# A change to a kernel

A Trainium2 kernel in raw Bass. Each change is traced through the code before it is run; then its result is given, and at the end why.

## The inputs

From the reference program:

~~~python
D_MODEL = 1024
BATCH = 1
SEQ = 256
DEPTH = 1
HEAD_DIM = 64
BLK = 128
NEG_INF = -1e30
SWA_WINDOW = 128
A_Q_HEADS = 4
A_KV_HEADS = 2
A_GROUP = A_Q_HEADS // A_KV_HEADS
A_COLS = (A_Q_HEADS + 2 * A_KV_HEADS) * HEAD_DIM
DILATED_PAIRS = ((128, 1), (512, 4), (2048, 16))
B_N_GROUPS = len(DILATED_PAIRS)
B_HEADS_PER_GROUP = 4
B_HEADS = B_N_GROUPS * B_HEADS_PER_GROUP
B_COLS = 3 * B_HEADS * HEAD_DIM
SEQ_ALIGN = BLK * max(d for _, d in DILATED_PAIRS)
C_HEADS = 8
C_NOPE = 64
C_ROPE = 32
C_V = 64
Q_LORA = 256
KV_LORA = 128
ROPE_THETA = 10000.0
C_COLS = Q_LORA + KV_LORA + C_ROPE
N_IN = A_COLS + B_COLS + C_COLS
D_MIX = A_Q_HEADS * HEAD_DIM + B_HEADS_PER_GROUP * HEAD_DIM + C_HEADS * C_V
N_BUCKETS = 32
MAX_DISTANCE = 2048
N_BIAS_HEADS = A_Q_HEADS + B_HEADS
N_GROUPS = 4
EXPERTS_PER_GROUP = 8
N_EXPERTS = N_GROUPS * EXPERTS_PER_GROUP
TOP_K = 2
D_EXPERT = 256
ROW_BLK = 256
DEEPNORM_ALPHA = (2 * DEPTH) ** 0.25
DEEPNORM_BETA = (8 * DEPTH) ** -0.25
def setup_inputs(seed=0):
    out = dict(first_inputs(seed))
    for name, value in second_inputs(seed + 1).items():
        if name != "x":
            out[name + "_2"] = value
    return out
def setup_inputs(seed=0):
    import zlib
    import numpy as np
    out = dict(_drawn_inputs(seed))
    spreads = {}
    factors = {'sinks': 7.357,
     'rel_bias': 2.99,
     'mla_q_norm': 4.641,
     'b_route_group': 4.45,
     'gqa_q_norm_2': 8.0,
     'gqa_k_norm_2': 8.0,
     'mem_norm_2': 8.0,
     'diff_lambda_2': 2.882,
     'diff_subln_2': 8.0,
     'b_route_expert': 2.982}
    for name, (base, spread) in spreads.items():
        noise = np.random.default_rng([zlib.crc32(name.encode()), seed]).standard_normal(out[name].shape)
        drawn = base * np.exp(spread * noise) if base else spread * noise
        out[name] = __import__('jax').numpy.asarray(drawn.astype(out[name].dtype))
    for name, factor in factors.items():
        out[name] = (out[name] * factor).astype(out[name].dtype)
    return out
~~~

## The kernel

This version passes the check below. Parts that the changes do not touch are left out, as marked.

~~~python
import math
from contextlib import ExitStack
import numpy as np
import concourse.bass as bass
from concourse import mybir
F32 = mybir.dt.float32
BF16 = mybir.dt.bfloat16
F32R = mybir.dt.float32r
I32 = mybir.dt.int32
ALU = mybir.AluOpType
ACT = mybir.ActivationFunctionType
X = mybir.AxisListType.X
# ... lines 13 to 15 left out
KC = D // P
# ... lines 17 to 22 left out
A_HEADS, B_HEADS, B_GROUPS, C_HEADS = 4, 4, 3, 8
# ... lines 24 to 27 left out
A_COLS, B_COLS = 512, 2304
# ... lines 29 to 33 left out
DE = 256
# ... lines 35 to 37 left out
PLACES = P // AT_ONCE
BUNCHES = EXPERTS // AT_ONCE
# ... lines 40 to 48 left out
_WIDTHS = [("ident", P), ("causal", P), ("cos_c", 2 * HALF), ("sin_c", 2 * HALF), ("swap", P), ("headsum", P),
           ("before", P), ("cos_lin", T), ("sin_lin", T), ("cos_ax", T), ("sin_ax", T), ("places", T), ("first32", EXPERTS), ("round_from", (ROUNDS - 1) * BUNCHES)]
CONST = {}
# ... lines 52 to 58 left out
def constants():
# ... lines 60 to 80 left out
    c["places"] = np.broadcast_to(t[None, :], (P, T))
# ... lines 82 to 94 left out
    for g, dil in enumerate(DILATIONS):
        at = A_HEADS + g * B_HEADS
        seen[at:at + B_HEADS] = (dist >= 0) & (dist % dil == 0) & (dist // dil <= P)
# ... lines 98 to 112 left out
FIRST_LOADS = EARLY + ((2, K_C), (3, X_T), (4, 9), (5, 10), (16, TILES_MID), (17, BIAS_HIGH), (18, BIAS_LOW),
# ... lines 114 to 120 left out
def expert_slots():
    at = [k for _, k in sorted(FIRST_LOADS)]
    free = [k for k in at if k not in ONCE]
    for i in range(len(at), PER_BUNCH * BUNCHES):
# ... lines 125 to 133 left out
        at.append(k)
        free.remove(at[-1])
        free.append(at[-1])
    return at
# ... lines 138 to 159 left out
def schedule():
# ... lines 161 to 182 left out
    for l in range(LAYERS):
# ... lines 184 to 193 left out
        steps = ([("D", l, h) for h in range(D_HEADS)] + [("G", l, h) for h in range(G_HEADS)]
                 + [("M", l, h) for h in range(M_HEADS)])
        tiles = [[6, 7], [8, 15], [16, 12], [13], [14], [17, 9], [18], [20], [19], [10], [22], [11], [21], [23], [], []]
        before, behind = ([[] for _ in range(len(steps) + 2)] for _ in range(2))
# ... lines 198 to 214 left out
    return turns
TURNS = schedule()
JOBS = [job for jobs, _ in TURNS for job in jobs if job[0] != "swap"]
ROPES = [job[1:] for jobs, _ in TURNS for job in jobs if job[0] == "swap"]
JOB = {job: n for n, job in enumerate(JOBS)}
BY_DVE = [job[0] in TAKEN_BY_DVE for job in JOBS]
def taken(n):
    return sum(BY_DVE[m] == BY_DVE[n] for m in range(n + 1))
STEPS = [s for _, s in TURNS if isinstance(s, tuple)]
STEP = {s: n for n, s in enumerate(STEPS)}
S_JOBS = {"A": 1, "B": 3, "C": 1, "D": 2, "G": 1, "M": 1}
T_JOBS = {"A": 1, "B": 3, "C": 1, "D": 1, "G": 1, "M": 1}
def s_first(step):
    return sum(S_JOBS[s[0]] for s in STEPS[:step])
def t_first(step):
    return sum(T_JOBS[s[0]] for s in STEPS[:step])
def opens(step):
    return STEPS[step] in (("A", 0, 0), ("D", 0, 0), ("D", 1, 0))
def outputs_together():
    groups = []
    for n, (kind, l, h) in enumerate(STEPS):
        if kind != "B" and h % 2:
            groups[-1].append(n)
        else:
            groups.append([n])
    return groups
OUTS = outputs_together()
OUT_OF = {n: g for g, steps in enumerate(OUTS) for n in steps}
LAST_OUT_1 = OUT_OF[STEP[("B", 0, B_HEADS - 1)]] + 1
def due_out(step):
    last = step - 2
    return OUT_OF[last] if not opens(step) and not opens(step - 1) and OUTS[OUT_OF[last]][-1] == last else None
LONG = ("tile1", "bv", "tile2", "mv")
# ... lines 248 to 254 stand in the diff
    first = s_first(LATER)
    return n % 3 if n < first else (n - first) % 4
S_BEFORE = {n: max((m for m in range(n) if s_at(m) == s_at(n)), default=None) for n in range(len(S_OWNER))}
def t_at(n):
    return 3 + n % 2 if n < t_first(LATER) else 4
def item_of(job):
    kind = job[0]
    if kind == "cnat":
        return ["c_q", "c_kv"]
    if kind == "tile1":
        n = job[1]
        return ["a_q"] if n < 2 else ["a_kv"] if n < 4 else [f"b_q{(n - 4) // 2}"] if n < 10 else [f"b_k{(n - 10) // 2}"]
    if kind == "bv":
        return [f"b_v{job[1]}"]
    if kind == "y1":
        return [f"w_out{job[1]}"]
    if kind in ("mk", "mv"):
        return [f"mem_{kind[1]}{job[1]}"]
    if kind == "tile2":
        return [f"in{job[1]}_{job[2] // 2}"]
    if kind == "y2":
        return [f"out{job[1]}_{job[2]}"]
    return []
LAST_JOB = {}
for _n, _job in enumerate(JOBS):
    for _name in item_of(_job):
        LAST_JOB[_name] = _n
UNITS = 6
A_Q_TILES = (("tile1", 0), ("tile1", 1))
OF_TILES, OF_ITEMS = ("tile1", "tile2"), ("bv", "y1", "y2")
SPLITS = []
for _job in JOBS:
# ... lines 287 to 294 left out
    what = SPLITS[split]
    return [JOB[what]] if what[0] in OF_TILES else [JOB[what + (tt,)] for tt in range(2)]
def freed_by(split):
    before = [UNIT_OWNER[u - UNITS] for u, owner in enumerate(UNIT_OWNER) if owner == split and u >= UNITS]
# ... lines 299 to 326 left out
MIX_LAST = [[("C", 0, C_HEADS - 1), ("B", 0, 1), ("B", 0, B_HEADS - 1)]] + [
    [("D", l, 3), ("G", l, 3), ("M", l, M_HEADS - 3), ("M", l, M_HEADS - 1)] for l in range(LAYERS)]
# ... lines 329 to 331 left out
def build(nc, ins, out):
    ctx = ExitStack()
    with ctx:
# ... lines 335 to 366 left out
        psum = ctx.enter_context(nc.psum_tensor("psum", [P, 8, 512], F32))
        def bank(n):
            return psum[:, n, :]
# ... lines 370 to 376 left out
        ident, swap, headsum, before = c_("ident"), c_("swap"), c_("headsum"), c_("before")
# ... lines 378 to 432 left out
        gate_e = tiles[:, 768:1024]
        hidden = tiles[:, 1024:1280]
        hiddenT = tiles[:, 1280:1536].rearrange("p (k s) -> p k s", k=2)
        y_e = v_nat[:, 0:1024]
        gathered2 = [q_c[:, 1024 * m:1024 * m + 1024].rearrange("p (k s) -> p k s", k=KC) for m in range(2)]
# ... lines 438 to 474 left out
        cosined = [router_w[:, 0:T], c_("places")]
# ... lines 476 to 526 left out
        placed, gathered_ready, gathered_out = sem("placed"), sem("gathered_ready"), sem("gathered_out")
        back_ready, back_out = sem("back_ready"), sem("back_out")
        gu_half = sem("gu_half")
        gu_ready, gate_exped, hidden_done = sem("gu_ready"), sem("gate_exped"), sem("hidden_done")
# ... lines 531 to 534 left out
        last_half, last_gu, last_gate = sem("last_half"), sem("last_gu"), sem("last_gate")
        last_hidden, last_hT, last_hT_out = sem("last_hidden"), sem("last_hT"), sem("last_hT_out")
# ... lines 537 to 547 left out
        act_chain, dve_chain, moe_chain = sem("act_chain"), sem("dve_chain"), sem("moe_chain")
# ... lines 549 to 560 left out
        def _(sp):
            def source(name):
# ... lines 563 to 573 left out
                if name[:2] == "b_":
                    at = A_COLS + 768 * "qkv".index(name[2]) + 256 * int(name[3])
                    return k_rows(w_in, at, at + 256)
# ... lines 577 to 579 left out
                if name[:4] == "mem_":
                    at = 256 * "kv".index(name[4])
                    return k_rows(ins["w_mem_kv_2"][int(name[5])], at, at + 256)
# ... lines 583 to 596 left out
            def expert_done(n):
                b, j = divmod(n - FIRST_EXPERT, PER_BUNCH)
                if b == BUNCHES - 1:
                    return (last_half, 1) if j < GATE_UP // 2 else (last_gu, 1) if j < GATE_UP else (last_y, 2)
                if j < GATE_UP // 2:
                    return gu_half, b + 1
                return (gu_ready, b + 1) if j < GATE_UP else (y_ready, 2 * b + 2)
# ... lines 604 to 629 left out
            def load_expert(n):
# ... lines 631 to 634 left out
                if b == 0 and j < GATE_UP:
                    half = j // AT_ONCE
                    for m, name in enumerate(("w_expert_gate", "w_expert_up")):
                        w = ins[name][0, e].rearrange("(p k) n -> p k n", p=P)
                        sp.dma_start(to[:, SLOT // 2 * m:SLOT // 2 * m + SLOT // 2].rearrange("p (k n) -> p k n", n=DE),
# ... lines 640 to 715 left out
        def _(pool):
            def small_loads():
                def vec(at, n, src):
                    pool.dma_start(vec_rows[at:at + n, 0:src.shape[1]], src).then_inc(vec_in, 16)
# ... lines 720 to 727 left out
                for at, name in ((35, "diff_subln_2"), (37, "gqa_q_norm_2"), (39, "gqa_k_norm_2")):
                    for j in range(2):
                        pool.dma_start(vec_rows[at:at + 2, HD * j:HD * j + HD], ins[name]).then_inc(vec_in, 16)
# ... lines 731 to 753 left out
            pool.wait_ge(gu_ready, 2)
# ... lines 755 to 770 left out
        def _(pe):
            def arrived(name):
                pe.wait_ge(loaded[slot_of(ITEM[name])], all_loaded(ITEM[name]))
            def product(dst, left, right, first, last):
                pe.matmul(dst, left[0], right[0], start=first, stop=False)
                pe.matmul(dst, left[0], right[1], start=False, stop=False)
                return pe.matmul(dst, left[1], right[0], start=False, stop=last)
# ... lines 778 to 786 left out
            def natural_product(dst, job, low, order, waits, first=True, last=True):
# ... lines 788 to 790 left out
                for k in order:
                    if k in waits:
                        pe.wait_ge(mix_lows, waits[k])
                    mm = product(dst[:, 0:COLS], (a_high3[:, k, own], low[:, k, own]), [a[:, k, :] for a in w],
                                 first and k == order[0], last and k == order[-1])
# ... lines 796 to 802 left out
            def output_ahead(job, chunks):
# ... lines 804 to 810 left out
                natural_product(bank(6 + n % 2), job, mix_low3, chunks, waits, first=chunks[0] == 0, last=False)
# ... lines 812 to 826 left out
            def run(job, j):
# ... lines 828 to 851 left out
                elif kind == "cnat":
                    tt = job[1]
                    from_act(("xt", tt, 1))
                    if tt == 0:
                        busy_with(mixT[:, 0:T], BUSY_FIRST[1])
# ... lines 857 to 945 left out
                elif kind == "rank":
                    pe.wait_ge(const_late_in, 16)
                    keep_busy(BUSY_CHOICE)
# ... lines 949 to 986 left out
            def run_scores(step):
# ... lines 988 to 1027 left out
                elif kind == "D":
                    if h % 2 == 0:
                        pe.wait_ge(roped, max(rope_nth(l, h // 2), rope_nth(l, 3 + h // 2)))
                        banks = [s_bank(n + m) for m in range(4)]
                        for tt in range(2):
                            for m in range(4):
                                q, k = (tile3[32 * m:32 * m + 32, at + h // 2, :] for at in (0, 3))
# ... lines 1035 to 1056 left out
            def run_turn(step):
# ... lines 1058 to 1060 left out
                for m in range(T_JOBS[kind]):
# ... lines 1062 to 1067 left out
                    if kind in "AC":
                        at = [0, P, 2 * P]
                    elif kind == "B":
                        at = [P * m, 3 * P + T * m, 3 * P + T * m + P]
                    else:
                        at = [0, T, P, T + P]
                    for c, a in enumerate(at):
                        mm = pe.transpose(dst[:, P * c:P * c + P], pr[:, a:a + P], ident)
                    mm.then_inc(turned, 1)
            def run_out(group):
# ... lines 1078 to 1106 left out
                for m in range(T_JOBS[kind]):
                    last = m == T_JOBS[kind] - 1
                    pe.wait_ge(turned_out, t_first(steps[-1]) + m + 1)
                    for tt in range(2):
                        for step in steps:
# ... lines 1112 to 1118 left out
                            elif kind in "ABC":
                                mm = pe.matmul(o[:, P:T], v, pt[:, T:T + P], start=False, stop=last)
                            else:
                                mm = pe.matmul(o, v, pt[:, T:2 * T], start=False, stop=last)
                mm.then_inc(o_ready, 1)
            def keep_busy(n, at=4):
                for _ in range(n):
                    pe.matmul(bank(at)[:, 0:T], ident, c_("places"), start=True, stop=True)
            def busy_with(a, n):
                for _ in range(n):
                    pe.matmul(bank(4)[:, 0:T], a[:, 0:P], a, start=True, stop=True)
            def gather_half(b, half):
                dst = bank(4 + half)
                for c in range(4):
                    k = 4 * half + c
                    for tt in range(2):
                        mm = pe.matmul(dst[:, P * c:P * c + P], x4[:, tt, k, :], places2[:, tt, :],
                                       start=(tt == 0), stop=(tt == 1))
                mm.then_inc(gathered_ready, 1)
            def turn_weighed():
                for tt in range(2):
                    mm = pe.transpose(bank(7)[:, P * tt:P * tt + P], weighed2[:, tt, :], ident)
                mm.then_inc(back_ready, 1)
            def gather(b):
                for half in range(2):
                    gather_half(b, half)
                turn_weighed()
            def turn_hidden(dst, done):
                for k in range(2):
                    mm = pe.transpose(dst[:, P * k:P * k + P],
                                      hidden.rearrange("p (q k) -> p k q", k=2)[:, k, :], ident)
                mm.then_inc(done, 1)
            def add_back(back, last=False):
                for tt in range(2):
                    for half in range(2):
                        mm = pe.matmul(bank(2 * tt + half), back[:, P * tt:P * tt + P],
                                       y_e[:, 512 * half:512 * half + 512], start=False, stop=last,
                                       skip_group_check=True)
                    if last:
                        mm.then_inc(moe_done, 1)
                if not last:
                    mm.then_inc(summed, 1)
            def gate_up(b, half):
                items = [bunch_item(b, AT_ONCE * half + e) for e in range(AT_ONCE)]
                for n in items:
                    pe.wait_ge(loaded[slot_of(n)], all_loaded(n))
                for k in range(4 * half, 4 * half + 4) if b == 0 else range(KC):
                    if k % 4 == 0:
                        pe.wait_ge(gathered_out, 2 * b + 1 + k // 4)
                    for e, n in enumerate(items):
                        places = slice(PLACES * e, PLACES * e + PLACES)
                        if b == 0:
                            w = expert_slot(n).rearrange("p (m k n) -> p m k n", m=2, k=4)[:, :, k % 4, :]
                            mm = pe.matmul(bank(6)[places, :], gathered2[0][:, k, places], w,
                                           start=(k == 0), stop=(k == KC - 1))
                        else:
                            mm = pe.matmul(bank(6)[places, DE * half:DE * half + DE], gathered2[b % 2][:, k, places],
                                           expert_slot(n)[:, DE * k:DE * k + DE], start=(k == 0), stop=(k == KC - 1))
                done = (last_half, last_gu) if b == BUNCHES - 1 else (gu_half, gu_ready)
                mm.then_inc(done[half], 1)
            def down(b):
                items = [bunch_item(b, GATE_UP + e) for e in range(AT_ONCE)]
                for n in items:
                    pe.wait_ge(loaded[slot_of(n)], all_loaded(n))
                for half in range(2):
                    for k in range(2):
                        for e, n in enumerate(items):
                            a = D * k + 512 * half
                            mm = pe.matmul(bank((7, 5)[half])[PLACES * e:PLACES * e + PLACES, :],
                                           hiddenT[:, k, PLACES * e:PLACES * e + PLACES],
                                           expert_slot(n)[:, a:a + 512], start=(k == 0), stop=(k == 1))
                    mm.then_inc(y_ready, 1)
            def last_down():
                items = [bunch_item(BUNCHES - 1, GATE_UP + e) for e in range(AT_ONCE)]
                for n in items[:2]:
                    pe.wait_ge(loaded[slot_of(n)], all_loaded(n))
                for i in range(2):
                    pe.wait_ge(top_rows_in[i], 16)
                for k in range(2):
                    if k:
                        for n in items[2:]:
                            pe.wait_ge(loaded[slot_of(n)], all_loaded(n))
                    for half in range(2):
                        for e, n in enumerate(items):
                            a = D * k + 512 * half
                            mm = pe.matmul(bank((7, 5)[half])[PLACES * e:PLACES * e + PLACES, :],
                                           hiddenT[:, k, PLACES * e:PLACES * e + PLACES],
                                           expert_slot(n)[:, a:a + 512], start=(k == 0), stop=(k == 1),
                                           skip_group_check=True)
                        if k:
                            mm.then_inc(last_y, 1)
            def turn_memory(k):
                pe.wait_ge(mem_scaled, 2)
                turn4(bank(4), mem4, k).then_inc(mem_turned, 1)
            def norm_rows(c):
                for q in range(4):
                    at = 57 + 4 * c + q
                    mm = pe.matmul(bank(4)[:, P * q:P * q + P], vecs[:, at:at + 1].to_broadcast([P, P]), ident,
                                   start=True, stop=True)
                mm.then_inc(rows_made, 1)
            def more_bunch(n):
# ... lines 1220 to 1223 left out
                for e in range(AT_ONCE):
                    pe.wait_ge(more_in, n * (32 * AT_ONCE) + 32 * (e + 1))
                    for part, w in enumerate((more_g, more_u)):
                        for k in range(KC):
                            mm = pe.matmul(bank(6)[PLACES * e:PLACES * e + PLACES, DE * part:DE * part + DE],
                                           gathered2[0][:, k, PLACES * e:PLACES * e + PLACES],
                                           w[:, DE * k:DE * k + DE], start=(k == 0), stop=(k == KC - 1))
                    if e < AT_ONCE - 1:
                        mm.then_inc(more_used, 1)
                mm.then_inc(gu_ready, 1)
                pe.wait_ge(hidden_done, m + 1)
                turn_hidden(bank(4), hT_ready)
                pe.wait_ge(hT_out, m + 1)
                pe.wait_ge(back_out, i + 1)
                for e in range(AT_ONCE):
                    pe.wait_ge(more_down_in, n * (16 * AT_ONCE) + 16 * (e + 1))
                    for half in range(2):
                        for k in range(2):
                            a = D * k + 512 * half
                            mm = pe.matmul(bank((7, 5)[half])[PLACES * e:PLACES * e + PLACES, :],
                                           hiddenT[:, k, PLACES * e:PLACES * e + PLACES], more_d[:, a:a + 512],
                                           start=(k == 0), stop=(k == 1))
                        if e == AT_ONCE - 1:
                            mm.then_inc(y_ready, 1)
                    if e < AT_ONCE - 1:
                        mm.then_inc(more_used, 1)
                pe.wait_ge(y0_out, m + 1)
                pe.wait_ge(y1_out, m + 1)
                add_back(backs[0])
            def more_rounds(some):
                with pe.If(some):
                    with pe.Fori(0, ROUNDS - 1) as r:
                        with pe.Fori(0, BUNCHES) as g:
                            flag = pe.value_load(flags[0:1, bass.ds(r * BUNCHES + g, 1)], min_val=0, max_val=1)
                            with pe.If(flag):
                                n = pe.value_load(flags[0:1, bass.ds(r * BUNCHES + g + 56, 1)], min_val=0, max_val=55)
                                more_bunch(n)
            def experts():
                keep_busy(1)
                pe.wait_ge(setup, 2)
                pe.wait_ge(ln_done, 2)
                pe.wait_ge(located, 1)
                gather_half(0, 0)
# ... lines 1267 to 1279 stand in the diff
                            pe.wait_ge(memT_out, b - MEM_AT)
                        if ROWS_AT < b <= ROWS_AT + 4:
                            pe.wait_ge(rows_out, b - ROWS_AT)
                        pe.wait_ge(placed, b + 2)
                        gather(b + 1)
                    if b == BUNCHES - 2:
                        pe.wait_ge(routed, 1)
                        some = pe.value_load(flags[0:1, 112:113], min_val=0, max_val=1)
                    last = b == BUNCHES - 1
                    if last:
                        keep_busy(BUSY_LAST)
                    pe.wait_ge(last_hidden if last else hidden_done, 1 if last else b + 1)
                    turn_hidden(bank(6), last_hT if last else hT_ready)
                    pe.wait_ge(last_hT_out if last else hT_out, 1 if last else b + 1)
                    pe.wait_ge(back_out, min(b + 2, BUNCHES))
                    pe.wait_ge(gathered_out, 2 * min(b + 2, BUNCHES))
                    if last:
                        last_down()
                    else:
                        down(b)
                    if b == 0:
                        for m in range(4):
# ... lines 1302 to 1307 stand in the diff
                    pe.wait_ge(last_y1 if last else y1_out, 1 if last else b + 1)
                    add_back(backs[b % 2], last)
                    if ROWS_AT <= b < ROWS_AT + 4:
                        if b >= MEM_AT:
                            pe.wait_ge(memT_out, b - MEM_AT + 1)
                        norm_rows(b - ROWS_AT)
                    if b == BUNCHES - 2:
                        pe.wait_ge(memT_out, KC // 2)
                        more_rounds(some)
            pe.wait_ge(warm, 1)
            busy_with(mixT[:, 0:T], BUSY_FIRST[0])
            j = step = drained = 0
            out_due = None
            for jobs, what in TURNS:
                if what in STEP:
                    step = STEP[what]
                    run_scores(step)
                    out_due = due_out(step)
                    if what[0] == "M" and what[2] == M_HEADS - 1:
                        output_ahead(("y2", what[1], 0, 0), range(5))
                    drained = 0
                for job in jobs:
                    if job[0] == "swap":
                        continue
                    if what in TURN_AHEAD and job == jobs[-1]:
                        run_turn(step - 1)
                    run(job, j)
                    j += 1
                    if out_due is not None and job[0] in LONG:
                        run_out(out_due)
                        out_due = None
                if out_due is not None:
                    run_out(out_due)
# ... lines 1341 to 1343 left out
                elif what is not None:
                    if not opens(step) and what not in TURN_AHEAD:
                        run_turn(step - 1)
                elif jobs == []:
                    if drained == 0:
                        if OUT_OF[step - 1] != OUT_OF[step]:
                            run_out(OUT_OF[step - 1])
                        if STEPS[step][0] == "M":
                            output_ahead(("y2", STEPS[step][1], 0, 1), range(3))
                        run_turn(step)
                        if STEPS[step][0] == "M":
                            output_ahead(("y2", STEPS[step][1], 0, 1), range(3, 5))
                    else:
                        run_out(OUT_OF[step])
                        if STEPS[step][0] == "M":
# ... lines 1359 to 1361 left out
        def _(act):
# ... lines 1363 to 1371 left out
            def take(job, j):
# ... lines 1373 to 1426 left out
                elif kind == "tile2":
                    l, n = job[1:]
                    if 12 <= n <= 15:
                        act.activation(sq_tile(n), src[:, 0:T], ACT.Square).then_inc(squared, 1)
                        at = (37 if n < 15 else 39) + l
                        op = act.activation(tile3[:, n, :], src[:, 0:T], ACT.Copy, scale=vecs[:, at:at + 1])
# ... lines 1433 to 1499 left out
            def take_turned(step):
                kind = STEPS[step][0]
                w = 3 * P if kind in "ABC" else 4 * P
                for m in range(T_JOBS[kind]):
                    n = t_first(step) + m
                    if n >= 4:
                        owner = max(s for s in range(len(STEPS)) if t_first(s) <= n - 4)
                        act.wait_ge(o_ready, OUT_OF[owner] + 1)
                    act.wait_ge(turned, n + 1)
                    act.activation(probsT[:, 512 * (n % 4):512 * (n % 4) + w], bank(t_at(n))[:, 0:w], ACT.Copy
                                   ).then_inc(turned_out, 1)
# ... lines 1511 to 1552 left out
            def memory_turned(k):
                act.wait_ge(mem_turned, k + 1)
                for l in range(LAYERS):
                    for c in range(2):
                        at = 16 + 8 * l + 2 * k + c
                        op = act.activation(memT[l][:, 2 * k + c, :], bank(4)[:, T * c:T * c + T], ACT.Copy,
                                            scale=vecs[:, at:at + 1])
# ... lines 1560 to 1568 left out
            def gate_exp(then, ready, done):
                act.wait_ge(*ready)
                then(act.activation(gate_e, bank(6)[:, 0:DE], ACT.Exp, scale=-1.0))
                then(act.activation(gate_e, gate_e, ACT.Ln, bias=1.0))
                act.activation(gate_e, gate_e, ACT.Exp, scale=-1.0).then_inc(done, 1)
            def hidden_out(src, ready, done):
                act.wait_ge(*ready)
                act.activation(hiddenT, src[:, 0:256].rearrange("p (k s) -> p k s", k=2), ACT.Copy).then_inc(done, 1)
            def y_half(ready, done):
                act.wait_ge(*ready)
                act.activation(y_e[:, 0:512], bank(7), ACT.Copy).then_inc(done, 1)
            def more_bunch(n):
                i, m = n + BUNCHES, n + BUNCHES - 1
                at = [0]
                def mlink(ins_):
                    at[0] += 1
                    ins_.then_inc(more_act_chain, 1)
                    act.wait_ge(more_act_chain, n * 2 + at[0])
                for half in range(2):
                    gathered_part(i, half, gathered2[0])
                gate_exp(mlink, (gu_ready, m + 1), gate_exped)
                hidden_out(bank(4), (hT_ready, m + 1), hT_out)
                act.wait_ge(summed, m)
                y_half((y_ready, 2 * m + 1), y0_out)
            def more_rounds():
                act.wait_ge(routed, 1)
                some = act.value_load(flags[0:1, 112:113], min_val=0, max_val=1)
                with act.If(some):
                    with act.Fori(0, ROUNDS - 1) as r:
                        with act.Fori(0, BUNCHES) as g:
                            flag = act.value_load(flags[0:1, bass.ds(r * BUNCHES + g, 1)], min_val=0, max_val=1)
                            with act.If(flag):
                                n = act.value_load(flags[0:1, bass.ds(r * BUNCHES + g + 56, 1)], min_val=0, max_val=55)
                                more_bunch(n)
            def experts():
                for half in range(2):
# ... lines 1605 to 1611 stand in the diff
                    hidden_out(bank(6), (last_hT, 1) if last else (hT_ready, b + 1), last_hT_out if last else hT_out)
                    if b:
                        act.wait_ge(summed, b)
                    y_half((last_y, 1) if last else (y_ready, 2 * b + 1), last_y0 if last else y0_out)
                    if b == MEM_AT - 1:
                        memory()
                    if MEM_AT <= b < MEM_AT + KC // 2:
                        memory_turned(b - MEM_AT)
                    if ROWS_AT <= b < ROWS_AT + 4:
                        norm_row(b - ROWS_AT)
                    if b == BUNCHES - 2:
                        more_rounds()
                act.wait_ge(last_y, 2)
                high(AT_EXPERTS[0])
                layer_stats(1, 0)
                high(AT_EXPERTS[1])
            j = step = drained = 0
            gates_due = []
            out_due = None
# ... lines 1631 to 1638 stand in the diff
                for job in jobs:
                    if job[0] == "swap":
                        continue
                    take_first = job[0] == "tile2" or job[0] == "y2" and job[2:] == (0, 0)
                    if not take_first and what not in SPLITS_BEHIND:
                        for n in SPLIT_AT.get(j, ()):
                            high(n)
                    if job == ("mk", 0, 1):
                        high(AT_EXPERTS[2])
                        layer_stats(1, 1)
                        start_layer(0, 0)
                    if job == ("mv", 0, 0):
                        start_layer(0, 1)
                    if job == ("mk", 1, 0):
                        start_layer(1, 1)
                    if job[0] == "xt2":
                        x_high(job[1] + 1, 2 * job[2] + job[3])
                    if job == ("tile1", 0):
                        act.wait_ge(c_sums, 1)
                        inverse_root(c_rs, c_sq).then_inc(c_rstd, 1)
                    if not BY_DVE[j]:
                        take(job, j)
                        if what in SPLITS_BEHIND:
                            for n in SPLIT_AT.get(j - 1, ()) if job != jobs[0] else ():
                                high(n)
                        elif take_first:
                            for n in SPLIT_AT.get(j, ()):
                                high(n)
                        if job == ("xt", 1, 1):
                            for half in range(2):
                                x_high(0, half)
                        if job[0] == "y2" and job[2] == 3:
                            l, tt = job[1], job[3]
                            act.wait_ge(y_sum, 2 * l + tt + 1)
                            inverse_root(y_rs[:, tt:tt + 1], y_ms[:, tt:tt + 1], 1.0 / D, eps6).then_inc(y_rstd, 1)
                        if job == ("y2", 0, 2, 1):
                            start_layer(1, 0)
                        if job == ("tile2", 0, 3):
                            act.wait_ge(lam_sum, 1)
                            act.activation(lam_e, lam_s, ACT.Exp).then_inc(lam_exp, 1)
                    elif job[:2] == ("y1", 3):
                        layer_stats(0, job[2])
                    elif job == ("logit", 1):
                        act.wait_ge(route_dif, 1)
                        act.activation(g_exp, g_dif, ACT.Exp).then_inc(route_exp, 1)
                        act.wait_ge(route_m, 1)
                        act.activation(e_x, e_t, ACT.Exp).then_inc(route_x, 1)
                    if job[0] == "tile2" and job[2] in GATE_TILES:
                        gates_due.append(job[1:])
                    if job[0] == "tile2" and job[2] == LAST_TILE:
                        mix_high(job[1] + 1, 0)
                    if out_due is not None and job[0] in LONG:
                        outs(out_due)
                        out_due = None
                    j += 1
                if out_due is not None:
                    outs(out_due)
                    out_due = None
# ... lines 1697 to 1703 stand in the diff
                    if what[0] == "M" and what[2] == 1:
                        mix_high(what[1] + 1, 1)
                    for due in gates_due[:1]:
                        gate_sigmoid(*due)
                    gates_due = gates_due[1:]
                    if what[0] in "DG" and STEP[what] - STEP[("D", what[1], 0)] in (4, 6, 8):
                        n = (STEP[what] - STEP[("D", what[1], 0)]) // 2 - 2
                        act.wait_ge(o_out, OUT_OF[STEP[("D", what[1], 2 * n)]] + 1)
                        act.activation(sq_tile(n), mix3[:, n, :], ACT.Square).then_inc(o_squared, 1)
                elif jobs == []:
                    if drained == 0:
                        if STEPS[step][0] == "M":
                            mix_high(STEPS[step][1] + 1, 2)
                        else:
                            mix_high(0, 1)
                        take_turned(step)
                    elif STEPS[step][0] == "M":
                        mix_high(STEPS[step][1] + 1, 3)
                    else:
                        mix_high(0, 2)
                    drained += 1
        @block.vector
        def _(dve):
            chain = [0]
            def link(ins_):
                chain[0] += 1
                ins_.then_inc(dve_chain, 1)
                dve.wait_ge(dve_chain, chain[0])
            def rope4(dst1, dst2, cos, sin, t, last=None):
                t1, t2, t3, t4 = t
                dve.tensor_tensor(t1, dst1, cos, ALU.mult)
                dve.tensor_tensor(t2, dst2, sin, ALU.mult)
                dve.tensor_tensor(t3, dst1, sin, ALU.mult)
# ... lines 1737 to 1919 left out
            def outs(group):
                kind, l, h = STEPS[OUTS[group][0]]
                chunk = {"A": 0, "B": 2, "C": 4, "D": 0, "G": 3, "M": 6}[kind] + h // 2
# ... lines 1923 to 1938 left out
            def centred(n, tt, ready, values):
                dve.wait_ge(*ready)
# ... lines 1941 to 2026 left out
                link(dve.tensor_copy(a[:, 1:n], more_f[:, 0:n - 1]))
                d = 1
                while d < n:
                    link(dve.tensor_copy(b[:, 0:d], a[:, 0:d]))
                    link(dve.tensor_tensor(b[:, d:n], a[:, d:n], a[:, 0:n - d], ALU.add))
                    a, b = b, a
                    d *= 2
                link(dve.tensor_copy(flags[:, 0:n], more_f))
                link(dve.tensor_copy(flags[:, n:2 * n], a))
                dve.tensor_copy(flags[:, 2 * n:2 * n + 1], any_more).then_inc(routed, 1)
            LINKS = 2
            def located_in(g, r, tt):
                if isinstance(g, int):
                    rk = rank3[:, tt, AT_ONCE * g:AT_ONCE * g + AT_ONCE]
                    pl = c_("places")[:, 0:PLACES]
                else:
                    rk = rank3[:, tt, bass.ds(g * AT_ONCE, AT_ONCE)]
                    at = CONST["places"][0] + PLACES
                    pl = const[:, bass.ds(r * PLACES + at, PLACES)]
                return dve.tensor_tensor(places4[:, tt], rk.unsqueeze(2).to_broadcast([P, AT_ONCE, PLACES]),
                                         pl.unsqueeze(1).to_broadcast([P, AT_ONCE, PLACES]), ALU.is_equal)
            def weigh(g):
                for tt in range(2):
                    gt = (gates3[:, tt, AT_ONCE * g:AT_ONCE * g + AT_ONCE] if isinstance(g, int)
                          else gates3[:, tt, bass.ds(g * AT_ONCE, AT_ONCE)])
                    op = dve.tensor_tensor(weighed4[:, tt], places4[:, tt],
                                           gt.unsqueeze(2).to_broadcast([P, AT_ONCE, PLACES]), ALU.mult)
                op.then_inc(placed, 1)
            def places(g, r, then):
                for tt in range(2):
                    op = located_in(g, r, tt)
                then(op)
                weigh(g)
# ... lines 2060 to 2068 stand in the diff
                dve.tensor_copy(y_e[:, 512:1024], bank(5)).then_inc(done, 1)
            def more_bunch(n, g, r):
                i, m = n + BUNCHES, n + BUNCHES - 1
                at = [0]
                def mlink(ins_):
                    at[0] += 1
                    ins_.then_inc(moe_chain, 1)
                    dve.wait_ge(moe_chain, n * LINKS + at[0])
                places(g, r, mlink)
                dve.wait_ge(summed, m)
                back_copy(i, backs[0])
                hidden_of(mlink, (gate_exped, m + 1), hidden_done)
                y_half((y_ready, 2 * m + 2), y1_out)
            def skip_or_run_more():
                some = dve.value_load(flags[0:1, 112:113], min_val=0, max_val=1)
                with dve.If(some):
                    with dve.Fori(0, ROUNDS - 1) as r:
                        with dve.Fori(0, BUNCHES) as g:
                            flag = dve.value_load(flags[0:1, bass.ds(r * BUNCHES + g, 1)], min_val=0, max_val=1)
                            with dve.If(flag):
                                n = dve.value_load(flags[0:1, bass.ds(r * BUNCHES + g + 56, 1)], min_val=0, max_val=55)
                                more_bunch(n, g, r)
            def experts():
                gates_of()
                dve.wait_ge(located, 1)
                weigh(0)
                back_copy(0, backs[0])
                places(1, None, link)
# ... lines 2097 to 2103 stand in the diff
                        places(b + 2, None, link)
                    y_half((last_y, 2) if last else (y_ready, 2 * b + 2), last_y1 if last else y1_out)
                    if b == BUNCHES - 2:
                        skip_or_run_more()
                    if b == MEM_AT - 1:
                        dve.wait_ge(mem_in, 16)
                        link(rms(mem_sq[:, 0:1], mem_nat[:, 0, :], D, mem_junk, 1e-6))
                        rms(mem_sq[:, 1:2], mem_nat[:, 1, :], D, mem_junk, 1e-6).then_inc(mem_sum, 1)
                dve.wait_ge(moe_done, 1)
                moments(0, summed_half)
                centred(1, 0, (rows_out, 4), summed_half)
                dve.wait_ge(moe_done, 2)
                moments(1, summed_half)
                scaled(1, 0)
                centred(1, 1, (rows_out, 4), summed_half)
                scaled(1, 1)
            def x_half(tt, half):
                return x2[:, tt, 512 * half:512 * half + 512]
            def summed_half(tt, half):
                return bank(2 * tt + half)
            def low(n):
                dve.wait_ge(highs, n + 1)
                if n == AT_EXPERTS[-1] + 1:
                    dve.wait_ge(lows, n)
                w_h, w_l = split_like_raw(n)
                dve.tensor_tensor(w_l, raw_of(n), as_f32(w_h), ALU.subtract).then_inc(lows, 1)
            def x_low_part(phase, part):
                dve.wait_ge(x_highs, x_part(phase, part))
                own = X_PARTS[phase][part]
                dve.tensor_tensor(x_low3[own], (xT3 if phase else xT_1)[own], as_f32(a_high3[own]), ALU.subtract
                                  ).then_inc(x_lows, 1)
            def mix_low_part(phase, part):
                dve.wait_ge(mix_highs, mix_part(phase, part))
# ... lines 2137 to 2175 left out
            for jobs, what in TURNS:
                if what in STEP:
# ... lines 2178 to 2182 left out
                    if not opens(step):
                        norms(step - 1)
                    if what[0] == "M" and what[2] == M_HEADS - 2:
# ... lines 2186 to 2293 left out
                elif what is None and jobs == []:
# ... lines 2295 to 2300 left out
                    if STEPS[step][0] == "M":
# ... lines 2302 to 2325 left out
~~~

## The check

Each version is built for the chip and then run in the instruction-level simulator with its race detector on. The run must end, and the outputs must be finite and agree with the reference within bounds. A version can fail by a data race, a semaphore race, a deadlock, NaN or inf, wrong values, a read of memory that it has not written, or a refusal by the build. The simulator fills memory that was never written with NaN and refuses most reads of bytes that still belong to an earlier tile. The race detector takes semaphore waits and drains, with what follows from them, as order. Queue order serves between TensorE's matmuls and transposes, except in the row-tile case below; on another engine it does not order a compute instruction's write after an earlier compute instruction's read, whatever the distance. It also counts as data races, when nothing orders them, two engines on one PSUM bank and 32-partition quadrant, reads included; two matmuls from different row tiles of one tiling mode into one bank and quadrant; and two Pool instructions in which different Q7 cores both read or both write the same 16 partitions, the cores being counted from each operand's start partition. A wait on an engine's compute instruction covers its earlier compute instructions. Most reads of SBUF or PSUM bytes last written under another tensor's name are refused, padding included.

## Change 1, to the kernel above

~~~diff
--- before.py
+++ after.py
@@ -248,7 +248,7 @@
 SPLITS_BEHIND = [("D", l, 1) for l in range(LAYERS)]
 TURN_AHEAD = [("D", l, h) for l in range(LAYERS) for h in (1, 2)]
 LAST_TILE = [job[2] for job in JOBS if job[0] == "tile2"][-1]
-BUSY_FIRST, BUSY_CHOICE, BUSY_UPS, BUSY_LAST = (4, 2), 12, 10, 4
+BUSY_FIRST, BUSY_CHOICE, BUSY_LAST = (4, 2), 12, 4
 S_OWNER = [n for n, s in enumerate(STEPS) for _ in range(S_JOBS[s[0]])]
 LATER = STEP[("D", 0, 0)]
 def s_at(n):
@@ -1267,13 +1267,12 @@
                 keep_busy(1, at=5)
                 pe.wait_ge(p_dve, taken(JOB[("rank",)]))
                 for b in range(BUNCHES):
-                    gate_up(b, 0)
+                    if b != 1:
+                        gate_up(b, 0)
                     if b == 0:
                         gather_half(0, 1)
                         pe.wait_ge(placed, 1)
                         turn_weighed()
-                    if b == BUNCHES - 1:
-                        keep_busy(BUSY_UPS)
                     gate_up(b, 1)
                     if b + 1 < BUNCHES:
                         if b > MEM_AT:
@@ -1302,6 +1301,7 @@
                             pe.matmul(bank(m), diagonal[:, P * (m // 2):P * (m // 2) + P],
                                       spread(x2[:, m // 2, :], m % 2),
                                       start=True, stop=False, skip_group_check=True)
+                        gate_up(1, 0)
                     if MEM_AT <= b < MEM_AT + KC // 2:
                         turn_memory(b - MEM_AT)
                     pe.wait_ge(last_y0 if last else y0_out, 1 if last else b + 1)
@@ -1605,7 +1605,7 @@
                     gathered_part(0, half, gathered2[0])
                 for b in range(BUNCHES):
                     last = b == BUNCHES - 1
-                    gate_exp(link, (last_gu, 1) if last else (gu_ready, b + 1), last_gate if last else gate_exped)
+                    gate_exp(link, (last_half, 1) if last else (gu_ready, b + 1), last_gate if last else gate_exped)
                     if not last:
                         for half in range(2):
                             gathered_part(b + 1, half, gathered2[(b + 1) % 2])
@@ -1631,8 +1631,6 @@
             for jobs, what in TURNS:
                 if what in STEP:
                     step = STEP[what]
-                    if what[0] == "M" and what[2] == 2:
-                        take_turned(step - 1)
                     exps(step)
                     out_due = due_out(step) if STEPS[step - 2][0] == "D" else None
                     drained = 0
@@ -1697,7 +1695,7 @@
                 if what == "experts":
                     experts()
                 elif what is not None:
-                    if not opens(step) and (what[0], what[2]) != ("M", 2):
+                    if not opens(step):
                         take_turned(step - 1)
                     if what == ("B", 0, 2):
                         mix_high(0, 0)
@@ -2060,9 +2058,11 @@
             def back_copy(i, to):
                 dve.wait_ge(back_ready, i + 1)
                 dve.tensor_copy(to, bank(7)[:, 0:256]).then_inc(back_out, 1)
-            def hidden_of(then, ready, done):
+            def hidden_of(then, ready, done, last=False):
                 dve.wait_ge(*ready)
                 then(dve.tensor_tensor(gate_e, gate_e, bank(6)[:, 0:DE], ALU.mult))
+                if last:
+                    dve.wait_ge(last_gu, 1)
                 dve.tensor_tensor(hidden, gate_e, bank(6)[:, DE:2 * DE], ALU.mult).then_inc(done, 1)
             def y_half(ready, done):
                 dve.wait_ge(*ready)
@@ -2097,7 +2097,7 @@
                 more_rounds()
                 for b in range(BUNCHES):
                     last = b == BUNCHES - 1
-                    hidden_of(link, (last_gate, 1) if last else (gate_exped, b + 1), last_hidden if last else hidden_done)
+                    hidden_of(link, (last_gate, 1) if last else (gate_exped, b + 1), last_hidden if last else hidden_done, last)
                     if b + 1 < BUNCHES:
                         back_copy(b + 1, backs[(b + 1) % 2])
                     if b + 2 < BUNCHES:
~~~

### Trace

1. The hunks, in order.
- H1: drops the constant `BUSY_UPS`.
- H2 (PE `experts`): `gate_up(b, 0)` is skipped at the loop head for b = 1. `keep_busy(BUSY_UPS)` between the two halves of the last bunch is removed. Touches banks 6 and 4.
- H3 (PE): `gate_up(1, 0)` is issued at the end of the `b == 0` block, after `down(0)`. Touches bank 6, `gathered2[1]`, `gu_half`, `gathered_out`, `loaded`.
- H4 (ACT): for the last bunch, `gate_exp` waits on `(last_half, 1)` instead of `(last_gu, 1)`. Touches bank 6 and `gate_e`.
- H5, H6 (ACT): at step ("M", l, 2), `take_turned(step - 1)` moves from before `exps(step)` to after the turn's jobs. Touches `turned`, `turned_out`, `o_ready`, `probsT`, bank `t_at(n)`.
- H7, H8 (DVE): `hidden_of` gains `last`, and waits on `last_gu` between its two multiplies. Touches bank 6.

2. H1 and the removed `keep_busy`. `BUSY_UPS` had one printed use, which H2 removes. `keep_busy` holds only matmuls into `bank(4)[:, 0:T]`, with no wait and no increment, so no semaphore count changes. Its removal leaves `gate_up(last, 1)` directly behind `gate_up(last, 0)` on PE.

3. What the halves write for b > 0: `pe.matmul(bank(6)[places, DE * half:DE * half + DE], ...)` with DE = 256. Half 0 fills columns 0:256 of bank 6 and half 1 fills columns 256:512 of the same bank. That is 1 KiB each, 2 KiB together, one bank. `places` runs over `PLACES * e` for all `AT_ONCE` experts, and `PLACES = P // AT_ONCE`, so each half writes all 128 partitions, all four quadrants. For b = BUNCHES − 1, `done = (last_half, last_gu)`. `last_half` reaches 1 at the end of half 0, and `last_gu` reaches 1 at the end of half 1.

4. H4, last bunch, ACT. `gate_exp` does `act.wait_ge(*ready)` and then `act.activation(gate_e, bank(6)[:, 0:DE], ACT.Exp, scale=-1.0)`. Before the change `ready` was `(last_gu, 1)`, so the read followed both halves. Now it is `(last_half, 1)`. The bytes read, columns 0:256, are complete at that point, so the values read are written ones.

Does anything keep this read apart from the matmuls of `gate_up(last, 1)` into columns 256:512?
- PE side: `gate_up(b, 1)` waits on `loaded[...]` for its items and on `gathered_out` at `2 * b + 1 + k // 4`, that is 2b+1 and 2b+2. Those increments come from the gathered parts for bunch b, which ACT issues in iteration b − 1, before this `gate_exp`. They order nothing against the read. `loaded` counts DMA completions. The first PE wait that follows from ACT's read is `pe.wait_ge(last_hidden ..., 1)`, after half 1.
- ACT side: earlier waits for PE, such as `hT_ready`, `summed`, `y_ready` and those of the extra rounds, are all met earlier on PE than `gate_up(last, 0)`. No wait on `last_gu` precedes the read.

The ACT read and PE's half-1 writes are therefore unordered on bank 6, in the same quadrants. The Trainium skill, "PSUM — Partial Sum Buffer", states that two engines on one bank and quadrant collide even at disjoint columns, and that PSUM must be guarded by bank, not by address. The check counts the same pairing as a data race. The suspicion stands.

5. H7/H8, last bunch, DVE. `hidden_of` waits `(last_gate, 1)`, raised by ACT's third activation, which now follows only from `last_half`. DVE then issues `dve.tensor_tensor(gate_e, gate_e, bank(6)[:, 0:DE], ALU.mult)`. The new `dve.wait_ge(last_gu, 1)` stands after this instruction and guards only the read of `bank(6)[:, DE:2 * DE]`. The second multiply is ordered. The first is a second unordered reader of bank 6 against half 1. ACT against DVE on bank 6 is closed by `last_gate`, since that wait covers ACT's earlier read.

6. H3, bank 6 at b = 0. `gate_up(1, 0)` now writes `bank(6)[:, 0:256]` after `down(0)`.
- ACT's last read of bank 6 for bunch 0 is `hidden_out(bank(6), (hT_ready, 1), hT_out)`. PE has already run `pe.wait_ge(hT_out, 1)`.
- DVE's reads in `hidden_of` are covered by `pe.wait_ge(hidden_done, 1)`.
- Between the new position and `gate_up(1, 1)`, ACT reads bank 7 and, in the gathered parts, lines left out. Its next read of bank 6 waits `(gu_ready, 2)`.

Bank 6 is clear here by `hT_out` ≥ 1.

7. H3, waits and counts. `gate_up(1, 0)` waits `gathered_out` ≥ 3 and ≥ 4. PE has already waited `2 * min(0 + 2, BUNCHES)` = 4, so these pass at once. `gu_half` goes to 1 at b = 0, to 2 at the moved call, and to 3 at b = 2, the same sequence as before, so `expert_done` keeps its meaning `gu_half, b + 1`.

The accumulation bits: the start matmuls for banks 0–3 come first, and the k = 0 `start` of `gate_up(1, 0)` clears bank 6 only. `add_back(backs[0])` in between writes banks 0–3. Half 0's group ends before half 1's start, as the loop in `gate_up` shows.

Can the wait on `loaded` for bunch 1's half-0 items hang? It now comes before `add_back` of b = 0. The slot-freeing events in `expert_done` for bunch 0 are `gu_half` 1, `gu_ready` 1 and `y_ready` 2, all raised by the end of `down(0)`. The slot assignment and any other SP waits are in lines left out.

8. H5/H6. At ("M", l, 2), the ACT order becomes `exps(step)`, the jobs' takes, `take_turned(step - 1)`. PE's order in the turn is `run_scores`, jobs, `run_out(out_due)`, `run_turn(step - 1)`. ("M", l, 2) is not in `TURN_AHEAD`, so the `turned` increment for step − 1 comes at the end of PE's turn, and ACT's wait at the end of its own turn matches that position.

`due_out` names step − 2 = ("M", l, 0), whose group is [M0, M1]. Its last member is not M0, so no `run_out` is due in this turn. Nothing printed on PE needs `turned_out` for M1 before `run_turn`. Each `take_turned` still runs once per step and in order, so `turned_out` counts are unchanged. The waits inside `exps` and `run_turn` are left out. The printed lines show no cycle.

9. Deadlock check on the new DVE wait. `last_gu` is raised by `gate_up(last, 1)`, which needs only loads and `gathered_out` 2b+2. Neither depends on `last_hidden`, so the wait is met.

10. Weighing. Steps 6, 7 and 9 close on named waits. Step 8 shows no fault in the printed lines, so it carries a small residual risk. Step 4 is a fault on every schedule, because no semaphore orders ACT's read of `bank(6)[:, 0:DE]` against PE's writes to `bank(6)[places, 256:512]`, and step 5 repeats it on DVE. The forecast is a reported PSUM bank conflict on bank 6 in the last bunch of `experts`, ACT's `Exp` against the half-1 matmuls first.

Verdict before the run: it fails with a data race (chance of passing: 4 in 100).

### Result

The version failed with a data race.

~~~text
PsumBankConflict: PSUM bank conflict (core 0): PE WRITE(psum) and the earlier Activation READ(psum) both use PSUM bank 6, partitions 0-31, and nothing orders them: the earlier instruction is Activation instruction #228 and engine PE is only synchronized with Activation instructions through #227.
Prior Instruction I-6134 : ACT Activation wait:S[last_half]>=1 out=[dt.float32@tiles_set+768:[[6144, 128], [1, 256]]] in=[dt.float32@psum_set+3072:[[4096, 128], [1, 256]], 0, -1, 0] func=ActivationFunctionType.Exp  update:S[act_chain]++1
Current Instruction I-3135 :  PE Matmult wait:S[gathered_out]>=15 out=[dt.float32@psum_set+3328:[[4096, 32], [1, 256]]] in=[dt.float32@mixT_set:[[2048, 128], [1, 256]], dt.float32@q_c_set+1024:[[2048, 128], [1, 32]]] start_tensor_calc=True stop_tensor_calc=False tile_size=(128, 32) tile_position=(0, 0) 
~~~

## Trying a fix

Step 4 found this fault, and step 5 its repeat on DVE. PE's I-3135 starts at `psum_set+3328`, column 256 of bank 6, with `gathered_out` ≥ 15; ACT's #228 (I-6134) reads from `+3072` after `last_half`. The halves need separate banks; bank 5 keeps the early `Exp`.

~~~diff
--- before.py
+++ after.py
@@ -1173,5 +1173,6 @@
                                            start=(k == 0), stop=(k == KC - 1))
                         else:
-                            mm = pe.matmul(bank(6)[places, DE * half:DE * half + DE], gathered2[b % 2][:, k, places],
+                            mm = pe.matmul(bank(5 if b == BUNCHES - 1 and half else 6)[places, DE * half:DE * half + DE],
+                                           gathered2[b % 2][:, k, places],
                                            expert_slot(n)[:, DE * k:DE * k + DE], start=(k == 0), stop=(k == KC - 1))
                 done = (last_half, last_gu) if b == BUNCHES - 1 else (gu_half, gu_ready)
@@ -2064,5 +2065,5 @@
                 if last:
                     dve.wait_ge(last_gu, 1)
-                dve.tensor_tensor(hidden, gate_e, bank(6)[:, DE:2 * DE], ALU.mult).then_inc(done, 1)
+                dve.tensor_tensor(hidden, gate_e, bank(5 if last else 6)[:, DE:2 * DE], ALU.mult).then_inc(done, 1)
             def y_half(ready, done):
                 dve.wait_ge(*ready)
~~~

Half 1 of the last bunch leaves bank 6 to ACT and DVE. Before it, `gathered_out` and `y1_out` close bank 5's earlier reads; after it, `last_down` writes bank 5 only behind `last_hidden`, and `keep_busy(BUSY_LAST)` stays on bank 4. DVE reads bank 5 after `last_gu`. No count or space changes. Residual risk lies in left-out bank 5 users, the moved `take_turned` and the early `gate_up(1, 0)` loads; it looks small. Chance of passing: 87 in 100.

The patched version passed the check.

The run confirms that with the last bunch's half 1 in bank 5 no conflict is reported and the values agree; the version was not run on a chip. The patch cures the fault and adds no wait. It keeps the early `Exp` and every hunk of the change. Separate banks are not the only cure of the race: the old wait for `last_gu` in `gate_exp` would order the reads too, but it would take back the early `Exp`. That `gathered_out` closes bank 5's earlier reads rests partly on the left-out `gathered_part`. The moved `take_turned` was not tested alone.

## Why change 1 failed

The rule that decides is per bank and quadrant, not per column: it comes from the message and from the Trainium skill's "PSUM — Partial Sum Buffer". Before the change, `gate_exp` waited for `(last_gu, 1)` in the last bunch, which placed ACT's read after both halves, and DVE's after ACT's.

A chip would be harmed where the two streams overlap: that page reports `PSUM_COLLISION` and mostly wrong reads, at disjoint columns too (not run on a chip here).

The trace in hindsight. Step 4 decided it: it named the pair of accesses and saw that the `gathered_out` wait of half 1 does not order them. One detail of step 6 is false: no gathered part runs on ACT in its window, because `gathered_part(1, ...)` comes before bunch 0's `hidden_out` and `gathered_part(2, ...)` comes after bunch 1's `gate_exp`, which waits for `(gu_ready, 2)`. The step's conclusion stands. Step 5's DVE race was not reported, as the run stopped at the first conflict (not run separately); it follows from the printed waits, and the patched version removes it too. Step 4's placing of the `gathered_out` increments, step 7's load waits and step 8's waits in `exps` and `run_turn` rested on left-out lines. The patched version keeps the moved `gate_up(1, 0)` and the moved `take_turned`, which settles the doubts of steps 7 and 8 for the simulator. The message settles step 4's, since PE is synchronized with ACT only up to the instruction before the read.

To carry over. When a wait is moved earlier so that one engine may access part of a PSUM tile while another still accesses the rest, compare bank and quadrant of the two parts, not their columns. Where both are the same, the two accesses need an order between them, or one of the parts needs another bank or other quadrants. If a part moves to another bank, every other access to that bank and quadrant in the same stretch, filler matmuls included, must be checked against it.
